# A change to a kernel

A Trainium2 kernel in raw Bass. Each change is traced through the code before it is run; then its result is given, and at the end why.

## The inputs

From the reference program:

~~~python
D_MODEL = 1024
BATCH = 1
SEQ = 512
DEPTH = 1
GRID_W = 64
CTX_LEN = 256
RMS_EPS = 1e-6
D_MIX = 2 * D_MODEL
HEAD_DIM = 64
SSD_WIDTH = D_MIX // 2
SSD_HEADS = SSD_WIDTH // HEAD_DIM
SSD_GROUPS = 4
SSD_HPG = SSD_HEADS // SSD_GROUPS
SSD_STATE = 128
SSD_CONV = 5
SSD_CHUNK = 128
SSD_CONV_DIM = SSD_WIDTH + 2 * SSD_GROUPS * SSD_STATE
HY_WIDTH = D_MIX - SSD_WIDTH
HY_HEADS = HY_WIDTH // HEAD_DIM
HY_ORDER = 2
HY_SHORT = 3
HY_EMB = 33
HY_BANDS = (HY_EMB - 1) // 2
HY_HIDDEN = 64
HY_TARGET = 1e-2
HY_FAST_DECAY = 0.3
HY_SLOW_DECAY = 1.5
HY_MAX_DECAY = math.log(HY_TARGET) / HY_FAST_DECAY
HY_MIN_DECAY = math.log(HY_TARGET) / HY_SLOW_DECAY
PEER_HEADS = 8
PEER_KEYS = 128
PEER_EXPERTS = PEER_KEYS * PEER_KEYS
PEER_TOPK = 16
PEER_DKEY = 256
PEER_BLOCK = 128
OFF_XBC = SSD_WIDTH
OFF_DT = OFF_XBC + SSD_CONV_DIM
OFF_HY = OFF_DT + 2 * SSD_HEADS
D_IN_PROJ = OFF_HY + (HY_ORDER + 1) * HY_WIDTH
DEPTH_2 = 2
N_EVEN = (DEPTH_2 + 1) // 2
N_ODD = DEPTH_2 // 2
def setup_inputs(seed=0):
    out = dict(first_inputs(seed))
    for name, value in second_inputs(seed + 1).items():
        if name != "x":
            out[name + "_2"] = value
    return out
def setup_inputs(seed=0):
    import zlib
    import numpy as np
    out = dict(_drawn_inputs(seed))
    spreads = {}
    factors = {'ssd_d': 2.803}
    for name, (base, spread) in spreads.items():
        noise = np.random.default_rng([zlib.crc32(name.encode()), seed]).standard_normal(out[name].shape)
        drawn = base * np.exp(spread * noise) if base else spread * noise
        out[name] = jnp.asarray(drawn.astype(out[name].dtype))
    for name, factor in factors.items():
        out[name] = (out[name] * factor).astype(out[name].dtype)
    return out
~~~

## The kernel

This version passes the check below. Parts that the changes do not touch are left out, as marked.

~~~python
import concourse.bass as bass
from concourse import mybir
from contextlib import ExitStack
import numpy as np
F32 = mybir.dt.float32
F32R = mybir.dt.float32r
U32 = mybir.dt.uint32
ALU = mybir.AluOpType
ACT = mybir.ActivationFunctionType
AX = mybir.AxisListType
NEG = -3.0e38
ALPHA = 4.0 ** 0.25
class Signals:
    def __init__(self, nc, ctx):
        self.nc, self.ctx = nc, ctx
        self.sems, self.place, self.n, self.dry = {}, {}, {}, True
    def sem(self, who):
        if who not in self.sems:
            self.sems[who] = self.ctx.enter_context(self.nc.semaphore("s_" + who))
        return self.sems[who]
    def on(self, who, *key):
        self.n[who] = self.n.get(who, 0) + 1
        self.mark(who, *key)
        return self.sem(who), 1
    def dma(self, who, *key):
        self.n[who] = self.n.get(who, 0) + 16
        self.mark(who, *key)
        return self.sem(who), 16
    def mark(self, who, *key):
        if key:
            now = (who, self.n.get(who, 0))
            assert (self.dry and self.place.get(key, now) == now) or self.place[key] == now, key
            self.place[key] = now
    def at(self, *key):
        if self.dry and key not in self.place:
            return None, 0
        who, n = self.place[key]
        return self.sem(who), n
    def last(self, who):
        return self.sem(who), self.n.get(who, 0)
# ... lines 41 to 43 left out
    def instruction(self, *args, **kw):
        return self
# ... lines 46 to 52 stand in the diff
    ("sinf", 2), ("hy_fb", 16), ("hy_norm", 8), ("norm2", 8), ("final_norm", 8), ("ln_g", 48), ("ln_b", 48),
    ("rg_cw", 16), ("rg_cb", 4), ("rg_ba", 4), ("rg_bx", 4), ("rg_lam", 4), ("ml_cw", 32), ("ml_cb", 8),
# ... lines 55 to 60 left out
    at, out = 0, {}
# ... lines 62 to 68 left out
def stream_order():
    out = [("w_mod", 0, 16), ("w_in", 0, 16), ("w_mod", 16, 32), ("w_in", 16, 32), ("w_out", 0, 16), ("wq", 0, 16),
           ("pu", 0, 128), ("pv", 0, 128)]
    out += [("f1i0", 0, 44), ("f1o0", 0, 22), ("ev", 0, 8), ("ev", 16, 8), *(("ev", 8 + i // 2 + 4 * (i % 2), 1) for i in range(8)), ("evo", 0, 8), ("f2i0", 0, 44), ("f2o0", 0, 22)]
    out += [("f1i1", 0, 44), ("f1o1", 0, 22), ("od", 0, 25), ("pause", 0, 3), ("odo", 0, 8), ("f2i1", 0, 44), ("f2o1", 0, 22)]
    return out
class Program:
    def __init__(self, nc, T, ctx):
        self.nc, self.T = nc, T
        self.S = Signals(nc, ctx)
        self.size = 53100
        self.at0 = (nc.sbuf_base + 63) // 64 * 64
        self.A = nc.alloc_sbuf_tensor_at("A", [128, self.size], F32, offset=self.at0)
        self.rounded = {}
        self.PS = [ctx.enter_context(nc.psum_tensor(f"ps{i}", [128, 512], F32)) for i in range(8)]
        self.top = 0
        self.st0 = self.al(1024 * RS)
        self.wr0 = self.al(2048 * RW)
        self.prm0 = self.al(NPRM)
        self.cst0 = self.al(NCST)
# ... lines 89 to 94 left out
        self.units = [(n, i + j) for n, i, m in stream_order() for j in range(m)]
        wq = max(u for u, x in enumerate(self.units) if x[0] == "wq")
        self.rest = self.units.index(("pause", 0))
        self.lo_of = ["g" if wq + RW < u <= wq + RW + UT or u == 16 else "v" for u in range(len(self.units))]
# ... lines 99 to 102 left out
        self.bank_of, self.before = {}, {}
# ... lines 104 to 109 left out
    def al(self, n):
        at = self.top
        self.top += (n + 7) // 8 * 8
        assert self.top <= self.size, (self.top, self.size)
        return at
    def v(self, at, n):
        return self.A[:, at:at + n]
    def vr(self, at, n):
        if (at, n) not in self.rounded:
            self.rounded[at, n] = self.nc.alloc_sbuf_tensor_at(f"r{len(self.rounded)}", [128, n], F32R, offset=self.at0 + 4 * at)
        return self.rounded[at, n][:, :]
    def prm(self, name, k=0, n=1):
        return self.v(self.prm0 + PRM[name][0] + k, n)
    def cst(self, name, k=0, n=None):
        at, m = CST[name]
        return self.v(self.cst0 + at + k, m if n is None else n)
    def H(self, k):
        return self.v(self.HX + 512 * k, 512)
# ... lines 128 to 131 left out
    def pair(self, at, nt, w=512):
# ... lines 133 to 145 left out
    def end(self, who, stage):
        self.S.mark(who, who, "end", stage)
    def after(self, e, who, stage):
        for o in "tvag":
            if o != who:
                e.wait_ge(*self.S.at(o, "end", stage))
    def take(self, who, K):
        c = self.cur[who]
        self.cur[who] = c + K
        return range(c // 8, (c + K) // 8)
    def load(self, s, u):
# ... lines 157 to 172 stand in the diff
    def weights_s(self, s, K):
        for u in self.take("s", K):
            self.load(s, u + RS)
    def weights_a(self, a, K):
        for u in self.take("a", K):
            self.hi(a, u + RW)
    def weights_v(self, v, K):
        for u in self.take("v", K):
            self.lo(v, "v", u + RW)
    def weights_g(self, g, K):
        for u in self.take("g", K):
            self.lo(g, "g", u + RW)
    def group(self, t, outs, rhss, K, *key, need=None, k0=0, first=True, final=True):
        S = self.S
        for k in range(k0, K):
            u, j = divmod(self.cur["t"], 8)
            self.cur["t"] += 1
            at = self.wr0 + 2048 * (u % RW)
            hi, lo = (self.vr(at + a, 1024)[:, 128 * j:128 * j + 128] for a in (0, 1024))
            if j == 0:
                t.wait_ge(*S.at("lo", u))
# ... lines 194 to 208 left out
    def part_hi(self, a, src, at, n, *key):
        a.activation(self.vr(at, n), src, ACT.Copy).then_inc(*self.S.on("a", *key))
    def part_lo(self, e, who, src, at, lo, n, *key):
        e.tensor_tensor(self.vr(lo, n), src, self.vr(at, n).bitcast(F32), ALU.subtract).then_inc(*self.S.on(who, *key))
    def rms_a(self, a, srcs, n, wk, tag, need):
        S = self.S
        for k, s in enumerate(srcs):
# ... lines 216 to 219 left out
            a.activation(self.v(wk + 512 * (k % 2), n), s, ACT.Square).then_inc(*S.on("a", "sq", tag, k))
    def rms_t(self, t, nt, n, wk, tag, b, mat="ones"):
        S = self.S
        for k in range(nt):
            t.wait_ge(*S.at("sq", tag, k))
            t.matmul(self.PS[b][:, 0:n], self.cst(mat), self.v(wk + 512 * (k % 2), n), start=k == 0, stop=k == nt - 1).then_inc(*S.on("t", "sqsum", tag, k))
    def rstd_v(self, v, nt, n, scale, eps, out, tag, b):
        S = self.S
# ... lines 228 to 230 left out
        S = self.S
# ... lines 232 to 234 left out
        S = self.S
        v.wait_ge(*S.at("root", tag))
        v.reciprocal(out, out).then_inc(*S.on("v", "rstd", tag))
    def apply_v(self, v, srcs, dsts, n, gains, r, tag, parts, shifted=True):
        S, nt = self.S, len(srcs)
# ... lines 240 to 247 left out
        S, nt = self.S, len(dsts)
# ... lines 249 to 251 left out
    def apply_a(self, a, dsts, n, shifts, tag, parts):
        S = self.S
        for k in range(len(dsts)):
            a.wait_ge(*S.at("scaled", tag, k))
            if shifts is not None:
                a.activation(dsts[k], dsts[k], ACT.Identity, bias=shifts[k], scale=1.0).then_inc(*S.on("a", "shifted", tag, k))
# ... lines 258 to 262 left out
    def norm_sums_g(self, g, tag, res, wk, mean):
        S = self.S
        q, d = self.v(wk, 512), self.v(wk + 1536, 512)
        if mean:
            g.wait_ge(*S.at(*res[1]))
            g.tensor_tensor(d, self.H(0), self.H(1), ALU.add).then_inc(*S.on("g"))
            for k in (2, 3):
                g.wait_ge(*S.at(*res[k]))
                g.wait_ge(*S.last("g"))
                g.tensor_tensor(d, d, self.H(k), ALU.add).then_inc(*S.on("g", "four", tag, k))
        for k in range(1, 7):
            if mean and k == 5:
                g.wait_ge(*S.at("four mean", tag))
                g.wait_ge(*S.at(*res[5]))
                g.tensor_tensor(d, self.H(4), self.H(5), ALU.add).then_inc(*S.on("g"))
            if mean and k == 6:
                g.wait_ge(*S.at(*res[6]))
                g.wait_ge(*S.last("g"))
                g.tensor_tensor(d, d, self.H(6), ALU.add).then_inc(*S.on("g", "sum", tag))
            g.wait_ge(*S.at("sq", tag, k))
            if k > 1:
                g.wait_ge(*S.at("sq sum", tag, k - 1))
            g.tensor_tensor(q, q, self.v(wk + 512 * (1 + k % 2), 512), ALU.add).then_inc(*S.on("g", "sq sum", tag, k))
    def norm_square_a(self, a, tag, k, need, wk):
        S = self.S
        a.wait_ge(*S.at(*need))
        if k >= 3:
            a.wait_ge(*S.at("sq sum", tag, k - 2))
# ... lines 291 to 294 left out
        S = self.S
# ... lines 296 to 298 left out
        S = self.S
# ... lines 300 to 306 left out
        S = self.S
# ... lines 308 to 314 left out
        S = self.S
# ... lines 316 to 330 left out
        S = self.S
# ... lines 332 to 335 left out
    def norm_apply_v(self, v, tag, last, dsts, gains, eps, banks, mean, parts):
        S = self.S
# ... lines 338 to 341 left out
        if mean:
# ... lines 343 to 348 left out
            v.wait_ge(*S.at("sq column", tag))
            v.wait_ge(*S.last("v"))
            v.scalar_tensor_tensor(out=var, in0=qcol[:, 0:4], scalar=1.0 / 1024, in1=nm, op0=ALU.mult, op1=ALU.add).then_inc(*S.on("v", "var", tag))
        else:
            v.wait_ge(*S.at("sq column", tag))
# ... lines 354 to 361 left out
        for k in range(8):
            if mean:
                v.wait_ge(*S.at("centred", tag, k))
            v.scalar_tensor_tensor(out=dsts[k], in0=self.H(k), scalar=gains[k], in1=self.PS[banks[2]][:, :], op0=ALU.mult, op1=ALU.mult).then_inc(*S.on("v", "scaled", tag, k))
# ... lines 366 to 370 left out
    def norm_apply_a(self, a, tag, dsts, shifts, parts):
        S = self.S
        for k in range(8):
# ... lines 374 to 377 left out
            if parts is not None:
                a.activation(self.vr(parts + 512 * k, 512), dsts[k], ACT.Identity, bias=shifts[k], scale=1.0).then_inc(*S.on("a"))
                a.wait_ge(*S.last("a"))
            a.activation(dsts[k], dsts[k], ACT.Identity, bias=shifts[k], scale=1.0).then_inc(*S.on("a", "whole", tag, k))
    def norm_parts_g(self, g, tag, dsts, parts):
        S = self.S
# ... lines 384 to 386 left out
    def group_pair(self, t, outs, rhs, keys, need):
        S = self.S
        u0 = self.cur["t"] // 8
        self.cur["t"] += 16
        for k in range(8):
            t.wait_ge(*S.at(*need[k]))
            for i in range(2):
                at = self.wr0 + 2048 * ((u0 + i) % RW)
                hi, lo = (self.vr(at + x, 1024)[:, 128 * k:128 * k + 128] for x in (0, 1024))
                if k == 0:
                    t.wait_ge(*S.at("lo", u0 + i))
# ... lines 398 to 405 left out
    def part_t(self, t, u, out, rhs, ks, *key, need=None, start=0, stop=7):
        S = self.S
        t.wait_ge(*S.at("lo", u))
        at = self.wr0 + 2048 * (u % RW)
        for k in ks:
            hi, lo = (self.vr(at + x, 1024)[:, 128 * (k % 8):128 * (k % 8) + 128] for x in (0, 1024))
# ... lines 412 to 421 left out
        S = self.S
# ... lines 423 to 425 left out
    def softplus_v(self, v, x, e, w, p, tag, parts=(0, 1, 2)):
        S = self.S
        on, last = S.on, S.last
# ... lines 429 to 450 left out
    def lay_first(self):
        self.top = self.base
        L = self.L1 = Area()
        L.CHX = self.al(4096)
        L.mark = self.top
        L.CHB, L.CHC = self.al(3072), self.al(2048)
        L.XTOK, L.BTOK, L.XDF, L.HS = self.al(6144), self.al(3072), self.al(4096), self.al(8192)
        L.WKB = self.al(2048)
        L.DT, L.AA, L.AC, L.DTE, L.ET, L.DW, L.S1, L.S2, L.S3 = (self.al(192) for _ in range(9))
        L.WDT = self.al(256)
        L.SCM, L.ROW, L.AL = self.al(16), self.al(1024), self.al(32)
        L.XN, L.XC, L.WK, L.SQ = L.HS, L.CHB, self.HX, L.HS
# ... lines 463 to 477 stand in the diff
                S.mark("t", "used", u)
        if k == 7:
# ... lines 480 to 503 stand in the diff
                               op0=ALU.add, op1=ALU.mult).then_inc(*S.on("v", "modcol", i))
    def pre_s(self, s):
        s.dma_start(self.v(self.prm0, NPRM), self.T["prm"]).then_inc(*self.S.dma("prm", "prm"))
        for u in range(RS):
            self.load(s, u)
        for n in range(4):
            self.weights_s(s, 32)
    def pre_t(self, t):
        S, L = self.S, self.L1
        t.wait_ge(*S.at("silu c"))
# ... lines 514 to 520 stand in the diff
                t.matmul(self.PS[0][:, :], self.cst("ones"), self.v(L.SQ, 512), start=True, stop=True).then_inc(*S.on("t", "sqsum", "x", 0))
                t.wait_ge(*S.at("squares", "ctx"))
                t.matmul(self.PS[1][:, 0:256], self.cst("ones"), self.v(L.SQ + 4096, 256), start=True, stop=True).then_inc(*S.on("t", "sqsum", "ctx", 0))
                for i in range(2):
# ... lines 525 to 531 stand in the diff
        self.end("t", "pre")
    def pre_a(self, a):
        S, L, T = self.S, self.L1, self.T
        a.dma_start(self.v(self.HX, 4096).rearrange("p (k t) -> p k t", k=8), T["xT"].rearrange("(k p) t -> p k t", p=128)).then_inc(*S.dma("x", "x"))
# ... lines 536 to 553 stand in the diff
            x = self.v(L.CHX + 512 * k, 512)
            a.wait_ge(*S.at("scaled", "x", k))
            a.activation(self.vr(L.XN + 512 * k, 512), x, ACT.Identity, bias=self.mod(0, k), scale=1.0).then_inc(*S.on("a"))
            a.wait_ge(*S.last("a"))
            a.activation(x, x, ACT.Identity, bias=self.mod(0, k), scale=1.0).then_inc(*S.on("a", "shifted", "x", k))
        for k in range(8):
            x, shift = self.v(L.BTOK + 256 * k, 256), self.v(self.MOD + 48 + k, 1)
            a.wait_ge(*S.at("scaled", "ctx", k))
            a.activation(self.vr(L.WKB + 256 * k, 256), x, ACT.Identity, bias=shift, scale=1.0).then_inc(*S.on("a"))
            a.wait_ge(*S.last("a"))
            a.activation(x, x, ACT.Identity, bias=shift, scale=1.0).then_inc(*S.on("a", "shifted", "ctx", k))
# ... lines 565 to 589 stand in the diff
            for i, at in ((0, 8), (1, 56)):
                v.scalar_tensor_tensor(out=self.v(self.COL + 8 * i + 4 * h, 4), in0=self.v(self.MOD + at + 4 * h, 4), scalar=1.0, in1=self.prm("norm1", 4 * h, 4),
                                       op0=ALU.add, op1=ALU.mult).then_inc(*S.on("v", "modcol half", i, h))
            v.wait_ge(*S.last("v"))
# ... lines 594 to 604 stand in the diff
            if k in (4, 6, 8):
                self.pre_lo_v(v, k - 2)
            if k == 5:
                self.weights_v(v, 8)
        for k in range(8):
            v.scalar_tensor_tensor(out=self.v(L.BTOK + 256 * k, 256), in0=self.v(L.XC + 256 * k, 256), scalar=self.col(1, k), in1=r2, op0=ALU.mult, op1=ALU.mult).then_inc(*S.on("v", "scaled", "ctx", k))
        self.end("v", "pre")
    def scaled_v(self, v, k, r1):
        S, L = self.S, self.L1
        v.scalar_tensor_tensor(out=self.v(L.CHX + 512 * k, 512), in0=self.H(k), scalar=self.col(0, k), in1=r1, op0=ALU.mult, op1=ALU.mult).then_inc(*S.on("v", "scaled", "x", k))
    def pre_lo_v(self, v, k):
        S, L = self.S, self.L1
        v.wait_ge(*S.at("shifted", "x", k))
        self.part_lo(v, "v", self.v(L.CHX + 512 * k, 512), L.XN + 512 * k, L.XN + 4096 + 512 * k, 512, "nlo", "x", k)
    def pre_g(self, g):
        S, L, T = self.S, self.L1, self.T
        g.dma_start(self.v(self.cst0, NCST), T["cst"]).then_inc(*S.dma("cst", "cst"))
        g.dma_start(self.v(L.XC, 2048).rearrange("p (k t) -> p k t", k=8), T["ctxT"].rearrange("(k p) t -> p k t", p=128)).then_inc(*S.dma("ctx", "ctx"))
        g.dma_start(self.v(L.WDT, 256), T["w_dt"]).then_inc(*S.dma("wdt", "wdt"))
        q = self.v(L.SQ + 4096, 256)
        for k in range(1, 8):
            g.wait_ge(*S.at("ctx sq", k))
            if k > 1:
                g.wait_ge(*S.last("g"))
            g.tensor_tensor(q, q, self.v(L.SQ + 4096 + 256 * k, 256), ALU.add).then_inc(*S.on("g"))
# ... lines 630 to 635 left out
        for k in range(8):
            g.wait_ge(*S.at("shifted", "ctx", k))
# ... lines 638 to 640 left out
        S, L = self.S, self.L1
# ... lines 642 to 645 left out
    def conv_t(self, t):
        S, L, PS = self.S, self.L1, self.PS
        u0 = self.cur["t"] // 8
        self.cur["t"] += 16
        xn, ctx = self.pair(L.XN, 8), lambda k: (self.vr(L.WKB + 256 * k, 256), self.vr(L.XDF + 2048 + 256 * k, 256))
        for rhs, name, b, n in ((xn, "x", 0, 512), (ctx, "ctx", 2, 256)):
            for k in range(8):
                t.wait_ge(*S.at("nlo", name, k))
                for i in range(2):
                    at = self.wr0 + 2048 * ((u0 + i) % RW)
                    hi, lo = (self.vr(at + x, 1024)[:, 128 * k:128 * k + 128] for x in (0, 1024))
                    if k == 0:
                        t.wait_ge(*S.at("lo", u0 + i))
                    xh, xl = rhs(k)
                    t.matmul(PS[b + i][:, 0:n], hi, xh, start=k == 0, stop=False)
                    t.matmul(PS[b + i][:, 0:n], hi, xl, start=False, stop=False)
                    m = t.matmul(PS[b + i][:, 0:n], lo, xh, start=False, stop=k == 7)
                    if k == 7 and b == 2:
                        m.then_inc(*S.on("t", "used", u0 + i))
# ... lines 665 to 671 stand in the diff
        m.then_inc(*S.on("t", "dt"))
        self.totok_t(t, 0)
        for o in range(2, 16):
            outs, rhss = [PS[o % 2][:, 0:512]], [xn]
            if o < 12:
                outs, rhss = outs + [PS[2 + o % 2][:, 0:256]], rhss + [ctx]
# ... lines 678 to 692 left out
        L = self.L1
# ... lines 694 to 699 left out
        S = self.S
# ... lines 701 to 713 left out
        S, L = self.S, self.L1
        b, b2 = 4 + 2 * (o % 2), 5 + 2 * (o % 2)
        dst, w, at = (L.XTOK, 1024, 128 * o) if o < 8 else (L.BTOK, 512, 128 * (o - 8))
# ... lines 717 to 720 left out
    def conv_v(self, v):
        S, L, PS = self.S, self.L1, self.PS
# ... lines 723 to 730 left out
        for o in range(16):
            self.weights_v(v, 8)
            if o == 14:
# ... lines 734 to 737 left out
                v.tensor_tensor(self.v(L.DTE, 192), PS[5][:, 0:192], self.v(L.AC, 192), ALU.subtract).then_inc(*S.on("v", "to end"))
# ... lines 739 to 744 left out
            v.tensor_scalar(self.v(ab, n), self.v(pb, n), self.prm("ssd_cw", o), self.prm("ssd_cb", o), ALU.mult, ALU.add).then_inc(*S.on("v"))
# ... lines 746 to 752 left out
            if o == 1:
                v.wait_ge(*S.at("dt"))
                v.tensor_tensor(d3, PS[7][:, 0:192].rearrange("p (c h) -> p c h", c=6), row6(self.prm("dt_bias", 0, 32)), ALU.add).then_inc(*S.on("v", "dt biased"))
# ... lines 756 to 763 left out
    def conv_a(self, a):
        S, L, PS = self.S, self.L1, self.PS
# ... lines 766 to 768 left out
        for o in range(16):
# ... lines 770 to 775 left out
            a.activation(self.v(pb + 2, 512), PS[o % 2][:, 0:512], ACT.Copy).then_inc(*S.on("a"))
            if o < 12:
                a.activation(self.v(pb + 518, 256), PS[2 + o % 2][:, 0:256], ACT.Copy).then_inc(*S.on("a"))
# ... lines 779 to 806 left out
    def states_g(self, g):
        S, L = self.S, self.L1
# ... lines 809 to 812 left out
        for n, (d, c) in enumerate(self.WALK):
            if n >= 2:
                g.wait_ge(*S.at("state mm", n - 2))
            g.tensor_tensor(self.v(L.WKB + 1024 * (n % 2), 1024).rearrange("p (h q) -> p h q", h=16),
                            self.v(L.XTOK + 1024 * c, 1024).rearrange("p (h q) -> p h q", h=16),
                            self.v(L.DW + 32 * c + 16 * d, 16).unsqueeze(2).to_broadcast([128, 16, 64]), ALU.mult).then_inc(*S.on("g", "xw", n))
        self.end("g", "states")
        for c in (2, 1):
            x = self.v(L.XTOK + 1024 * c, 1024).rearrange("p (h q) -> p h q", h=16)
            g.wait_ge(*S.at("xdf", c))
            g.tensor_tensor(x, x, self.v(L.DT + 32 * c + 16, 16).unsqueeze(2).to_broadcast([128, 16, 64]), ALU.mult).then_inc(*S.on("g", "xd", c))
    def states_t(self, t):
        S, L = self.S, self.L1
        t.wait_ge(*S.at("conv in", 15))
        for n, (d, c) in enumerate(self.WALK):
# ... lines 828 to 834 left out
            for g in range(3 * n, 3 * n + 3) if n < 8 else ():
                if g == 16:
                    t.wait_ge(*S.at("modrow", 4))
                self.modmm_t(t, 4 + g // 8, 6 + g // 8 % 2, range(g % 8, g % 8 + 1))
            if n in (5, 7):
                self.modtr_t(t, (n + 3) // 2, 4 + (n + 3) // 2 % 2)
        self.end("t", "states")
# ... lines 842 to 849 stand in the diff
            for q in range(2):
                o, ps = self.v(dst + 512 * q, 512), self.PS[2 * (n % 2) + q][:, :]
# ... lines 852 to 856 left out
                e = self.v(L.ET + 32 * c + 16 * d + 8 * q, 8).unsqueeze(2).to_broadcast([128, 8, 64])
# ... lines 858 to 862 left out
            S.mark("v", "state", n)
            if n in (3, 6, 8):
# ... lines 865 to 870 stand in the diff
        for h in range(16):
            a.activation(self.v(dst + 1024 * c + 64 * h, 64), self.v(L.XTOK + 1024 * c + 64 * h, 64), ACT.Copy, scale=self.v(L.DT + 32 * c + 16 * d + h, 1)).then_inc(*self.S.on("a"))
        self.S.mark("a", key, c)
# ... lines 874 to 887 stand in the diff
            self.weights_s(s, 32)
    def prod_s(self, s):
        S, L = self.S, self.L1
# ... lines 891 to 901 left out
    def prod_t(self, t):
        S, L, PS = self.S, self.L1, self.PS
        for o in range(8):
            g = o // 2
            if o < 5 and o != 1:
                t.wait_ge(*S.at("modrow", 6 + o))
                self.modmm_t(t, 7 + o, 6)
            if o < 6:
                if o:
                    t.wait_ge(*S.at("modset", 5 + o))
                self.modtr_t(t, 6 + o, 7)
            if o % 2 == 0:
                if g:
                    t.wait_ge(*S.at("cbm", g - 1))
                else:
                    t.wait_ge(*S.at("state", 9))
                    t.wait_ge(*S.at("modset", 5))
# ... lines 919 to 921 left out
            for h in (2 * o, 2 * o + 1):
                for d in range(2):
                    n = 2 * h + d
                    if n == 3:
                        t.wait_ge(*S.at("modrow", 7))
                        self.modmm_t(t, 8, 6)
# ... lines 928 to 930 left out
                    for c in range(4):
                        m = t.matmul(PS[3 + n % 3][:, 128 * c:128 * c + 128], self.v(L.AA + 32 * c + 16 * d + h, 1).to_broadcast([128, 128]),
                                     self.cst(("triF", "triB")[d]), start=True, stop=True)
                    m.then_inc(*S.on("t", "sums", n))
# ... lines 935 to 940 stand in the diff
        if hh == 0 and o >= 2:
# ... lines 942 to 956 left out
    def prod_a(self, a):
        S, L, PS = self.S, self.L1, self.PS
# ... lines 959 to 966 stand in the diff
                if n >= 4:
                    a.wait_ge(*S.at("products", n // 2 - 2))
# ... lines 969 to 974 stand in the diff
            if k == 6:
                a.wait_ge(*S.at("queries", 31))
            self.part_hi(a, self.v(L.XR[k], 512), L.XN2 + 512 * k, 512, "xn hi", k)
    def prod_v(self, v):
        S, L, PS = self.S, self.L1, self.PS
# ... lines 980 to 987 stand in the diff
            if o % 2 == 0:
                v.wait_ge(*S.at("cb", g))
# ... lines 990 to 992 left out
                for d in range(2):
                    cb = self.v(L.WKB + 1024 * (g % 2) + 512 * d, 512).rearrange("p (c t) -> p c t", c=4)
                    v.tensor_tensor(cb, PS[2][:, :].rearrange("p (c t) -> p c t", c=4),
                                    self.cst(("triF", "triB")[d]).unsqueeze(1).to_broadcast([128, 4, 128]), ALU.mult).then_inc(*S.on("v", "cbm d", g, d))
                S.mark("v", "cbm", g)
            for h in (2 * o, 2 * o + 1):
                for d in range(2):
# ... lines 1000 to 1004 left out
                    for c in range(4):
# ... lines 1006 to 1011 stand in the diff
                if h and h % 2 == 0:
# ... lines 1013 to 1023 left out
    def y_v(self, v, o):
        S, L = self.S, self.L1
        y = self.v(L.CHX + 512 * o, 512)
        v.wait_ge(*S.at("products", 2 * o + 1))
        v.scalar_tensor_tensor(out=y, in0=y, scalar=self.prm("ssd_d", o), in1=self.PS[o % 2][:, :], op0=ALU.mult, op1=ALU.add).then_inc(*S.on("v", "y", o))
    def prod_g(self, g):
        S, L = self.S, self.L1
# ... lines 1031 to 1047 left out
        S, L = self.S, self.L1
        for o in range(8):
            self.weights_s(s, 8)
    def gate_lo(self, e, who, k):
        S, L = self.S, self.L1
        e.wait_ge(*S.at("xn hi", k))
# ... lines 1054 to 1059 left out
        S, L, PS = self.S, self.L1, self.PS
# ... lines 1061 to 1076 left out
        S, L, PS = self.S, self.L1, self.PS
# ... lines 1078 to 1097 left out
        S, L = self.S, self.L1
# ... lines 1099 to 1114 left out
    def gate_scale_v(self, v, q):
        S, L = self.S, self.L1
        v.wait_ge(*S.at("rstd", ("ssd", q)))
        for i in (2 * q, 2 * q + 1):
            y = self.v(L.CHX + 512 * i, 512)
            v.scalar_tensor_tensor(out=y, in0=y, scalar=self.prm("ssd_norm", i), in1=self.gate_r(q), op0=ALU.mult, op1=ALU.mult).then_inc(*S.on("v"))
# ... lines 1121 to 1126 left out
        L = self.L2 = Area()
        L.OS, L.HF, L.YF = self.L1.CHX, self.L1.mark, self.L1.mark + 4096
        L.VC, L.UT = self.al(4096), self.al(4096)
        L.WK, L.XP = self.al(1028), self.al(2048)
        L.TB, L.KW, L.M, L.H2 = self.al(8192), self.al(2048), self.al(1536), self.al(512)
        L.DEC, L.W3 = self.HX, self.HX + 2048
        L.ZP, L.W12 = L.KW, L.KW + 1536
        L.h, L.kk = self.A[0:64, L.KW + 1024:L.KW + 1536], self.A[0:64, L.KW + 512:L.KW + 1024]
        L.hs = [self.A[0:64, L.H2:L.H2 + 512], self.A[0:64, L.W3 + 1536:L.W3 + 2048]]
        L.a, L.b, L.sm = (self.A[0:64, L.W3 + 512 * i:L.W3 + 512 * i + 512] for i in range(3))
        L.KWS, L.SQ = (L.OS, L.KW), L.OS + 2048
        L.ST = self.al(64)
# ... lines 1139 to 1144 left out
        L.norm = (0, 1, 2, 3)
        L.parts = [(L.HF + 512 * k, L.TB + 512 * k) for k in range(8)]
# ... lines 1147 to 1153 left out
        S, L = self.S, self.L2
# ... lines 1155 to 1158 left out
        S, L = self.S, self.L2
# ... lines 1160 to 1174 left out
        S, L = self.S, self.L2
# ... lines 1176 to 1178 left out
        S, L, T = self.S, self.L2, self.T
# ... lines 1180 to 1185 left out
        S, L, PS = self.S, self.L2, self.PS
# ... lines 1187 to 1199 left out
        S, L = self.S, self.L2
# ... lines 1201 to 1211 left out
        S, L = self.S, self.L2
# ... lines 1213 to 1216 left out
        S, L = self.S, self.L2
# ... lines 1218 to 1252 left out
        S, L, T = self.S, self.L2, self.T
# ... lines 1254 to 1268 left out
        S, L, T = self.S, self.L2, self.T
# ... lines 1270 to 1279 left out
        S, L = self.S, self.L2
# ... lines 1281 to 1287 left out
        S, L = self.S, self.L2
# ... lines 1289 to 1297 left out
        ps = self.bank_t(t, "fil", r, 8)
        t.matmul(ps[0:1, :], self.A[0:64, hh:hh + 1], L.a, start=True, stop=True).then_inc(*S.on("t", "fil", r, 8))
    def sums_v(self, v, r):
        S, L = self.S, self.L2
# ... lines 1302 to 1306 left out
        S, L = self.S, self.L2
# ... lines 1308 to 1323 left out
        S, L = self.S, self.L2
# ... lines 1325 to 1341 left out
        S, L = self.S, self.L2
# ... lines 1343 to 1350 left out
        S, L = self.S, self.L2
# ... lines 1352 to 1376 left out
        S, L = self.S, self.L2
# ... lines 1378 to 1388 left out
        S, L = self.S, self.L2
# ... lines 1390 to 1399 left out
        S, L = self.S, self.L2
# ... lines 1401 to 1413 left out
        S, L = self.S, self.L2
# ... lines 1415 to 1432 left out
        S, L = self.S, self.L2
# ... lines 1434 to 1441 left out
        S, L = self.S, self.L2
        ps = self.bank_t(t, "ut", o)
# ... lines 1444 to 1448 left out
        S, L = self.S, self.L2
# ... lines 1450 to 1454 left out
        S, L = self.S, self.L2
# ... lines 1456 to 1460 left out
        S, L = self.S, self.L2
# ... lines 1462 to 1468 left out
        S, L = self.S, self.L2
        ps = self.bank_t(t, "spread", o)
# ... lines 1471 to 1477 left out
        S, L = self.S, self.L2
# ... lines 1479 to 1481 left out
        S, L = self.S, self.L2
# ... lines 1483 to 1486 left out
        S, L = self.S, self.L2
# ... lines 1488 to 1492 left out
        S, L = self.S, self.L2
# ... lines 1494 to 1501 left out
        S, L = self.S, self.L2
# ... lines 1503 to 1507 left out
        S, L, T = self.S, self.L2, self.T
# ... lines 1509 to 1520 left out
        ps = self.bank_t(t, "wo", o) if ks[0] == 0 else self.ps("wo", o)
# ... lines 1522 to 1524 left out
        return tuple(self.vr(at, 512) for at in self.L2.parts[k])
    def long_t(self, t):
        S, L = self.S, self.L2
# ... lines 1528 to 1575 left out
        S, L = self.S, self.L2
# ... lines 1577 to 1615 left out
        S, L = self.S, self.L2
# ... lines 1617 to 1656 left out
        S, L = self.S, self.L2
# ... lines 1658 to 1672 left out
        L = self.L3 = Area()
        L.HN = self.HR
        self.top = L.HN + 8192
        L.XT, L.ROWS, L.ACC = self.al(1024), self.al(6144), self.al(1024)
        L.DOT, L.COEF, L.GATE, L.IDX = (self.al(128) for _ in range(4))
        L.SP = self.al(4 * NT)
        shared = self.top
        L.ET = self.al(3 * NT)
        mark = self.top
        L.QT, L.SK, L.SC0, L.S2 = self.al(8192), self.al(256), self.al(4096), self.al(1024)
        L.V16, L.IF, L.I16 = self.al(1024), self.al(1024), self.al(128)
        L.SV, L.EG, L.GG = (self.al(256) for _ in range(3))
# ... lines 1685 to 1865 left out
    def topk_v(self, v):
# ... lines 1867 to 1888 left out
        for tt in range(4):
            v.wait_ge(*last("v"))
            v4 = self.v(L.V16 + 256 * tt, 256).rearrange("p (h s k) -> p h s k", h=8, s=2)
            c4 = self.v(L.CA, 2048).rearrange("p (h a b) -> p h a b", h=8, a=16)
# ... lines 1893 to 2065 left out
    def prepare_a(self, a, c):
        S = self.S
        if 0 <= c < 128:
            ac, hi, lo = self.act_parts(c)
# ... lines 2070 to 2073 left out
    def prepare_g(self, g, c):
        S = self.S
        if 0 <= c < 128:
            ac, hi, lo = self.act_parts(c)
# ... lines 2078 to 2517 left out
    def even_a(self, a):
# ... lines 2519 to 2531 left out
        for n in range(8):
            a.wait_ge(*S.at("rg", n))
            a.activation(self.v((L.R, L.I)[n // 4] + 512 * (n % 4), 512), self.ps("rg", n)[:, :], ACT.Sigmoid,
                         bias=self.prm(("rg_ba", "rg_bx")[n // 4], n % 4), scale=1.0).then_inc(*on("a", "out", "rg", n))
# ... lines 2536 to 3629 left out
def blocks(w):
    K, N = w.shape
    a = w.reshape(K // 128, 128, N // 128, 128).transpose(2, 0, 1, 3)
    return units(a.reshape(-1, 128, 128))
def units(a):
# ... lines 3635 to 3668 left out
def lay_out(I):
# ... lines 3670 to 3673 left out
    P = {
# ... lines 3675 to 3690 left out
    prm = np.concatenate([P[n] for n, _ in PRM_COLS], 1)
# ... lines 3692 to 3739 left out
~~~

## The check

Each version is built for the chip and then run in the instruction-level simulator with its race detector on. The run must end, and the outputs must be finite and agree with the reference within bounds. A version can fail by a data race, a semaphore race, a deadlock, NaN or inf, wrong values, a read of memory that it has not written, or a refusal by the build. The simulator fills memory that was never written with NaN and refuses most reads of bytes that still belong to an earlier tile.

## Change 1, to the kernel above

~~~diff
--- before.py
+++ after.py
@@ -46,7 +46,6 @@
 class Area:
     pass
 RS, RW = 3, 3
-RAW = ("w_mod",)
 PRM_COLS = [
     ("c", 8), ("cctx", 8), ("b_mod", 48), ("norm1", 8), ("ssd_cw", 80), ("ssd_cb", 16), ("a_log", 32),
     ("dt_bias", 32), ("ssd_d", 8), ("ssd_norm", 8), ("hy_sw", 72), ("hy_sb", 24), ("hy_b1", 1), ("hy_b2", 1),
@@ -157,16 +156,19 @@
         if u < len(self.units) and self.units[u][0] != "pause":
             name, i = self.units[u]
             if u >= RS and self.units[u - RS][0] != "pause":
-                s.wait_ge(*self.S.at("used" if self.units[u - RS][0] in RAW else "lo", u - RS))
+                s.wait_ge(*self.S.at("used" if self.raw(u - RS) else "lo", u - RS))
             s.dma_start(self.v(self.st0 + 1024 * (u % RS), 1024), self.T[name][i]).then_inc(*self.S.dma(f"st{u % RS}", "load", u))
+    def raw(self, u):
+        name, i = self.units[u]
+        return name == "w_mod" and 16 <= i < 28
     def hi(self, a, u):
-        if u < len(self.units) and self.units[u][0] not in RAW + ("pause",):
+        if u < len(self.units) and self.units[u][0] != "pause" and not self.raw(u):
             a.wait_ge(*self.S.at("load", u))
             if u >= RW and self.units[u - RW][0] != "pause":
                 a.wait_ge(*self.S.at("used", u - RW))
             a.activation(self.vr(self.wr0 + 2048 * (u % RW), 1024), self.v(self.st0 + 1024 * (u % RS), 1024), ACT.Copy).then_inc(*self.S.on("a", "hi", u))
     def lo(self, e, who, u):
-        if u < len(self.units) and self.units[u][0] not in RAW + ("pause",) and self.lo_of[u] == who:
+        if u < len(self.units) and self.units[u][0] != "pause" and not self.raw(u) and self.lo_of[u] == who:
             at = self.wr0 + 2048 * (u % RW)
             e.wait_ge(*self.S.at("hi", u))
             e.tensor_tensor(self.vr(at + 1024, 1024), self.v(self.st0 + 1024 * (u % RS), 1024), self.vr(at, 1024).bitcast(F32), ALU.subtract).then_inc(*self.S.on(who, "lo", u))
@@ -463,15 +465,26 @@
         self.top = L.mark
         L.XN2 = self.al(8192)
         self.top = L.AL + 32
+        L.SC4 = self.al(32)
         L.XR = [L.BTOK + 512 * k for k in range(6)] + [self.al(512), L.ROW]
+    def modrows(self, n):
+        return 2 if 4 <= n < 7 else 4
     def modmm_t(self, t, n, b, ks=range(8)):
         S, L = self.S, self.L1
         for k in ks:
             u, j = divmod(self.cur["t"], 8)
             self.cur["t"] += 4
-            if j == 0:
-                t.wait_ge(*S.at("load", u))
-            m = t.matmul(self.PS[b][0:2, :], self.v(L.SCM + 2 * k, 2), self.v(self.st0 + 1024 * (u % RS) + 128 * j, 512), start=k == 0, stop=k == 7)
+            if self.raw(u):
+                if j == 0:
+                    t.wait_ge(*S.at("load", u))
+                m = t.matmul(self.PS[b][0:2, :], self.v(L.SCM + 2 * k, 2), self.v(self.st0 + 1024 * (u % RS) + 128 * j, 512), start=k == 0, stop=k == 7)
+            else:
+                if j == 0:
+                    t.wait_ge(*S.at("lo", u))
+                    t.wait_ge(*S.at("c parts"))
+                hi, lo = (self.vr(self.wr0 + 2048 * (u % RW) + x, 1024)[:, 128 * j:128 * j + 512] for x in (0, 1024))
+                t.matmul(self.PS[b][0:4, :], self.vr(L.SC4, 32)[:, 4 * k:4 * k + 4], hi, start=k == 0, stop=False)
+                m = t.matmul(self.PS[b][0:4, :], self.vr(L.SC4, 32)[:, 4 * k:4 * k + 4], lo, start=False, stop=k == 7)
             if j == 4 or k == ks[-1]:
                 m.then_inc(*S.on("t"))
             if j == 4:
@@ -480,24 +493,33 @@
             S.mark("t", "modmm", n)
     def modtr_t(self, t, n, b):
         S, L = self.S, self.L1
+        R = self.modrows(n)
         t.wait_ge(*S.at("modrow", n))
         for o in range(4):
             at = L.ROW + 512 * (n % 2) + 128 * o
-            m = t.transpose(self.PS[b][:, 2 * o:2 * o + 2], self.A[0:2, at:at + 128], self.A[0:2, self.cst0:self.cst0 + 2])
+            m = t.transpose(self.PS[b][:, R * o:R * o + R], self.A[0:R, at:at + 128], self.A[0:R, self.cst0:self.cst0 + R])
         m.then_inc(*S.on("t", "modtr", n))
     def modrow_v(self, v, n, b):
         S, L = self.S, self.L1
+        R = self.modrows(n)
         v.wait_ge(*S.at("modmm", n))
         if n >= 2:
             v.wait_ge(*S.at("modtr", n - 2))
         at = L.ROW + 512 * (n % 2)
-        v.tensor_copy(self.A[0:2, at:at + 512], self.PS[b][0:2, :]).then_inc(*S.on("v", "modrow", n))
+        v.tensor_copy(self.A[0:R, at:at + 512], self.PS[b][0:R, :]).then_inc(*S.on("v", "modrow", n))
     def modset_v(self, v, n, b):
         S = self.S
+        R = self.modrows(n)
         v.wait_ge(*S.at("modtr", n))
         m3 = self.v(self.MOD, 96).rearrange("p (a o) -> p o a", a=2)[:, 4 * n:4 * n + 4, :]
-        v.tensor_tensor(m3, self.PS[b][:, 0:8].rearrange("p (o a) -> p o a", a=2),
-                        self.prm("b_mod", 4 * n, 4).unsqueeze(2).to_broadcast([128, 4, 2]), ALU.add).then_inc(*S.on("v", "modset", n))
+        ps = self.PS[b][:, 0:4 * R].rearrange("p (o a) -> p o a", a=R)
+        bias = self.prm("b_mod", 4 * n, 4).unsqueeze(2).to_broadcast([128, 4, 2])
+        if R == 2:
+            v.tensor_tensor(m3, ps, bias, ALU.add).then_inc(*S.on("v", "modset", n))
+        else:
+            v.tensor_tensor(m3, ps[:, :, 2:4], bias, ALU.add).then_inc(*S.on("v"))
+            v.wait_ge(*S.last("v"))
+            v.tensor_tensor(m3, m3, ps[:, :, 0:2], ALU.add).then_inc(*S.on("v", "modset", n))
     def modcol_v(self, v, i, at, name):
         S = self.S
         v.scalar_tensor_tensor(out=self.v(self.COL + 8 * i, 8), in0=self.v(self.MOD + at, 8), scalar=1.0, in1=self.prm(name, 0, 8),
@@ -514,7 +536,7 @@
         for n in range(4):
             if n >= 2:
                 t.wait_ge(*S.at("modrow", n - 2))
-            self.modmm_t(t, n, 2 + n % 2, range(6) if n == 3 else range(8))
+            self.modmm_t(t, n, 2 + n % 2, range(4) if n == 3 else range(8))
             if n == 2:
                 t.wait_ge(*S.at("cst"))
                 t.wait_ge(*S.at("squares", "x"))
@@ -525,7 +547,7 @@
                     self.modtr_t(t, i, 4 + i)
         t.wait_ge(*S.at("modset", 0))
         self.modtr_t(t, 2, 4)
-        self.modmm_t(t, 3, 3, range(6, 8))
+        self.modmm_t(t, 3, 3, range(4, 8))
         t.wait_ge(*S.at("modset", 1))
         self.modtr_t(t, 3, 5)
         self.warm_t(t, 6, 2)
@@ -536,18 +558,24 @@
         a.wait_ge(*S.at("prm"))
         pc = self.prm("c", 0, 16).rearrange("p (a k) -> p k a", a=2)
         a.activation(self.v(L.SCM, 16).rearrange("p (k a) -> p k a", a=2), pc, ACT.Silu).then_inc(*S.on("a", "silu c"))
+        c4 = self.vr(L.SC4, 32).rearrange("p (k r) -> p k r", r=4)
+        a.wait_ge(*S.last("a"))
+        a.activation(c4[:, :, 0:2], self.v(L.SCM, 16).rearrange("p (k a) -> p k a", a=2), ACT.Copy).then_inc(*S.on("a", "c upper"))
         a.activation(self.v(L.AL, 32), self.prm("a_log", 0, 32), ACT.Exp).then_inc(*S.on("a", "a exp"))
-        a.wait_ge(*S.at("x"))
-        for k in range(8):
-            a.activation(self.v(L.SQ + 512 * k, 512), self.H(k), ACT.Square).then_inc(*S.on("a", "x sq", k))
-        a.wait_ge(*S.at("ctx"))
-        for k in range(8):
-            a.activation(self.v(L.SQ + 4096 + 256 * k, 256), self.v(L.XC + 256 * k, 256), ACT.Square).then_inc(*S.on("a", "ctx sq", k))
+        for u in range(RW):
+            self.hi(a, u)
+        for c in range(13):
+            self.weights_a(a, 8)
+            if c == 4:
+                a.wait_ge(*S.at("x"))
+            for k in range(2 * c - 8, 2 * c - 6) if 4 <= c < 8 else ():
+                a.activation(self.v(L.SQ + 512 * k, 512), self.H(k), ACT.Square).then_inc(*S.on("a", "x sq", k))
+            if c == 8:
+                a.wait_ge(*S.at("ctx"))
+            for k in range(4 * c - 32, 4 * c - 28) if 8 <= c < 10 else ():
+                a.activation(self.v(L.SQ + 4096 + 256 * k, 256), self.v(L.XC + 256 * k, 256), ACT.Square).then_inc(*S.on("a", "ctx sq", k))
         self.rstd_a(a, self.v(L.XTOK + 1024, 512), "x")
         self.rstd_a(a, self.v(L.XTOK + 2560, 256), "ctx")
-        for n in range(3):
-            self.weights_a(a, 32)
-        self.weights_a(a, 8)
         for k in range(8):
             if k in (1, 3):
                 self.weights_a(a, 16 if k == 1 else 8)
@@ -565,25 +593,35 @@
         self.end("a", "pre")
     def pre_v(self, v):
         S, L = self.S, self.L1
+        c4 = self.vr(L.SC4, 32).rearrange("p (k r) -> p k r", r=4)
+        v.wait_ge(*S.at("c upper"))
+        v.tensor_tensor(c4[:, :, 2:4], self.v(L.SCM, 16).rearrange("p (k a) -> p k a", a=2), c4[:, :, 0:2].bitcast(F32), ALU.subtract).then_inc(*S.on("v", "c parts"))
+        for u in range(RW):
+            self.lo(v, "v", u)
         q = self.v(L.SQ, 512)
-        for k in range(1, 8):
-            v.wait_ge(*S.at("x sq", k))
-            if k > 1:
-                v.wait_ge(*S.last("v"))
-            v.tensor_tensor(q, q, self.v(L.SQ + 512 * k, 512), ALU.add).then_inc(*S.on("v"))
-        S.mark("v", "squares", "x")
         r1, r2 = self.v(L.XTOK + 1024, 512), self.v(L.XTOK + 2560, 256)
-        for n in range(2):
-            self.modrow_v(v, n, 2 + n)
+        for c in range(12):
+            self.weights_v(v, 8)
+            if c in (3, 7):
+                self.modrow_v(v, c // 4, 2 + c // 4)
+            for k in range(max(2 * c - 8, 1), 2 * c - 6) if 4 <= c < 8 else ():
+                v.wait_ge(*S.at("x sq", k))
+                if k > 1:
+                    v.wait_ge(*S.last("v"))
+                v.tensor_tensor(q, q, self.v(L.SQ + 512 * k, 512), ALU.add).then_inc(*S.on("v"))
+            if c == 7:
+                S.mark("v", "squares", "x")
         self.rstd_v(v, 1, 512, 1.0 / 1024, 1e-6, r1, "x", 0)
         self.rstd_v(v, 1, 256, 1.0 / 1024, 1e-6, r2, "ctx", 1)
         for n in range(2):
             self.modset_v(v, n, 4 + n)
+        self.modrow_v(v, 2, 2)
+        self.weights_v(v, 8)
         self.rstd_v2(v, r1, "x")
         xn = [self.v(L.CHX + 512 * k, 512) for k in range(8)]
         for h in range(2):
-            self.modrow_v(v, 2 + h, 2 + h)
             if h:
+                self.modrow_v(v, 3, 3)
                 self.scaled_v(v, 2, r1)
             self.modset_v(v, 2 + h, 4 + h)
             v.wait_ge(*S.last("v"))
@@ -594,11 +632,9 @@
             if h == 0:
                 for k in range(2):
                     self.scaled_v(v, k, r1)
-        for n in range(3):
-            self.weights_v(v, 32)
         self.pre_lo_v(v, 0)
         self.rstd_v2(v, r2, "ctx")
-        self.weights_v(v, 24)
+        self.weights_v(v, 16)
         for k in range(3, 9):
             if k < 8:
                 self.scaled_v(v, k, r1)
@@ -665,7 +701,7 @@
                         S.mark("t", "proj", i)
             t.wait_ge(*S.at("wdt"))
             t.wait_ge(*S.at("shifted", name, 7))
-            for tt in range(4) if b == 0 else (4, 5):
+            for tt in (0, 1) if b == 0 else (2, 3, 4, 5):
                 for k in range(8):
                     x = self.v(L.CHX + 512 * k + 128 * tt, 128) if tt < 4 else self.v(L.BTOK + 256 * k + 128 * (tt - 4), 128)
                     m = t.matmul(PS[7][:, 32 * tt:32 * tt + 32], x, self.v(L.WDT + 32 * k, 32), start=k == 0, stop=k == 7)
@@ -842,8 +878,7 @@
     def states_v(self, v):
         S, L = self.S, self.L1
         self.after(v, "v", "conv")
-        for n in range(3):
-            self.weights_v(v, 32)
+        self.weights_v(v, 72)
         for n, (d, c) in enumerate(self.WALK):
             dst = self.state_after(d, c)
             before = None if n % 5 == 0 else self.state_after(*self.WALK[n - 1])
@@ -865,6 +900,7 @@
                 self.modrow_v(v, {3: 4, 6: 5, 8: 6}[n], {3: 6, 6: 7, 8: 6}[n])
             if n in (7, 9):
                 self.modset_v(v, (n + 1) // 2, 4 + (n + 1) // 2 % 2)
+        self.weights_v(v, 24)
         self.end("v", "states")
     def scaled_tokens_a(self, a, dst, c, d, key):
         L = self.L1
@@ -874,14 +910,14 @@
     def states_a(self, a):
         S, L = self.S, self.L1
         self.after(a, "a", "conv")
-        for n in range(3):
-            self.weights_a(a, 32)
+        self.weights_a(a, 72)
         for c in (0, 3, 2, 1):
             self.scaled_tokens_a(a, L.XDF, c, 0, "xdf")
         for c, n in ((0, 2), (3, 7)):
             a.wait_ge(*S.at("xw", n))
             a.wait_ge(*S.last("a"))
             self.scaled_tokens_a(a, L.XTOK, c, 1, "xd")
+        self.weights_a(a, 24)
         self.end("a", "states")
     def states_s(self, s):
         for n in range(3):
@@ -935,6 +971,8 @@
                 if h:
                     self.products_t(t, h - 1)
         self.products_t(t, 15)
+    def row_ahead(self, n):
+        return 2 <= n < 6 or (8 <= n < 20 and n % 4 < 3)
     def products_t(self, t, h):
         S, L, PS = self.S, self.L1, self.PS
         o, hh = h // 2, h % 2
@@ -959,8 +997,8 @@
         self.after(a, "a", "states")
         a.activation(self.stat(4)[:, 0:1], self.cst("one1"), ACT.Exp).then_inc(*S.on("a"))
         for o in range(8):
-            if o < 5:
-                self.weights_a(a, 32)
+            if o < 5 and o != 1:
+                self.weights_a(a, 8 if o else 32)
             for n in range(4 * o, 4 * o + 4):
                 ea, dm = self.v(L.WK + 512 * (n % 4), 512), self.v(L.WK + 2048 + 512 * (n % 4), 512)
                 a.wait_ge(*S.at("sums", n))
@@ -969,6 +1007,8 @@
                 a.activation(ea, PS[3 + n % 3][:, :], ACT.Exp).then_inc(*S.on("a", "decay", n))
                 a.wait_ge(*S.at("decay min", n))
                 a.activation(dm, dm, ACT.Exp).then_inc(*S.on("a", "decay exp", n))
+                if self.row_ahead(n):
+                    self.weights_a(a, 8)
         a.wait_ge(*S.at("cb", 3))
         for k in range(8):
             a.wait_ge(*S.at("xn back", k))
@@ -980,8 +1020,9 @@
         self.after(v, "v", "states")
         for o in range(8):
             g = o // 2
+            if o < 5 and o != 1:
+                self.weights_v(v, 8 if o else 32)
             if o < 5:
-                self.weights_v(v, 32)
                 self.modrow_v(v, 7 + o, 6)
             if o < 6:
                 self.modset_v(v, 6 + o, 7)
@@ -1006,6 +1047,8 @@
                         v.tensor_scalar(self.v(dm + 128 * c, 128), PS[3 + n % 3][:, 128 * c:128 * c + 128], self.v(L.AC + 32 * c + 16 * d + h, 1), 0.0,
                                         ALU.subtract, ALU.min).then_inc(*S.on("v"))
                     S.mark("v", "decay min", n)
+                    if self.row_ahead(n):
+                        self.weights_v(v, 8)
                     if d:
                         v.wait_ge(*S.at("decay exp", n))
                         v.tensor_tensor(self.v(dm, 512), self.v(dm, 512), self.v(L.WKB + 1024 * (g % 2) + 512, 512), ALU.mult).then_inc(*S.on("v", "weights", n))
~~~

### Trace

1. Hunks in order.
- `RAW` is dropped. `raw(u)` is true only for `w_mod` 16..27. `load`, `hi` and `lo` switch on it (staging slots u%3, `wr0` slots u%3).
- `L.SC4` takes 32 words after `L.AL`, so `XR[6]` moves up by 32.
- `modmm_t` gains a split F32R path with four output rows. `modtr_t`, `modrow_v` and `modset_v` use R = 2 or 4.
- `pre_t` splits `modmm` 3 at k=4. `pre_a` and `pre_v` build SC4, take units 0..2 and interleave weights with the squares.
- `conv_t` moves dt tiles 2 and 3 from the x half to the ctx half (PS[7], `L.CHX`).
- `states_*` splits 96 into 72 + 24. `prod_*` spreads its weights through `row_ahead`.

2. Unit numbers. `w_mod` 0..15 are u=0..15, `w_in` 0..15 are u=16..31, and `w_mod` 16..47 are u=32..63. Each `modmm` covers 8·4/8 = 4 units, so n=0..3 use u=0..15, n=4..6 use u=32..43 and n=7..11 use u=44..63. Raw units 32..43 match `modrows` 2 for n=4..6 exactly.

3. Cursor totals. `pre_a`: 13·8+16+8 = 128 (before: 96+8+24 = 128). `pre_v`: 96+8+16+8 = 128 (before: 96+24+8). States: 72+24 = 96. Prod: 32 at o=0, 8 each at o=2,3,4, and `row_ahead` true for n=2..5, 8,9,10, 12,13,14, 16,17,18, which is 13·8 = 104. The sum is 160 = 5·32. All counts agree.

4. Does the start deadlock? A takes hi 0..2 and V lo 0..2. hi 3 needs `used` 0, which T gives in `modmm` 0. V's c=3 does lo 6 (needs used 3), then `modrow` 0, whose `modmm` 0 ends at unit 3. c=7 does lo 10 (used 7), then `modrow` 1, whose `modmm` ends at unit 7. T's `modmm` 2 waits only `modrow` 0. V's c=11 does lo 14, needing used 11, and T has issued units 8..11 before it waits on the squares. `squares x` is marked at c=7, after k=6,7. This part closes.

5. Middle of pre. T waits for squares of ctx; A produces them at c=8 and 9, before hi 13. T then issues `modtr` 0 and 1, and `modmm` 3 for k=0..3, units 12 and 13, with lo 12 and 13 done. A's c=12 does hi 15 on used 12. V meanwhile does `rstd_v`, `modset` 0 and 1, `modrow` 2, then lo 15. T waits `modset` 0, does `modtr` 2, then units 14 and 15. `modrow` 3 follows lo 15 in V's order. With the old k=6 split T would have needed unit 14 earlier; k=4 avoids any cycle. A's `rstd_a` stands behind hi 15, which needs no V root. Closed.

6. Are SC4's bytes written before T reads? A writes `c4[:, :, 0:2]` under `vr(L.SC4, 32)`. V waits `c upper`, writes columns 2:4 and increments `c parts`; T waits for it before the first use. A's increment precedes V's, so both halves are covered. All operands are F32R under the `vr` name. `hi` starts at 128j with j 0 or 4 and spans 512, inside 1024. The output is 512 fp32, one bank. Rows 0,1 give c_hi·(w_hi+w_lo), rows 2,3 give c_lo·(w_hi+w_lo), and their sum is the product.

7. Four-row transpose. `PS[b][:, 4o:4o+4]` covers columns 0..15; the identity slice is `A[0:4, cst0:cst0+4]`, the same corner as the 2×2 one. Whether the table there is a full identity is in left-out lines, though `cst` blocks are 128 wide in their printed matmul uses. `modset_v` writes m3 from 2:4 plus bias, waits `last("v")`, then adds 0:2. Each instruction has one PSUM input, which the PSUM page of the Trainium skill permits. The mark sits on the second instruction. Closed.

8. Raw/nonraw borders. hi 44 waits used 41, a raw unit marked by T; slot 2's last split weights were unit 29, read earlier in T's order. T's states cover units 32..43 for n<8, and A and V take 44..46 at the stage end. `load(44)` waits used 41 since `raw(41)`. Closed. Does V's or A's 72 skip anything? 35..43 are all raw, so nothing is issued.

9. Prod. o=0: A does hi 47..50, hi 50 on used 47 from `modmm` 7. T's n==3 `modmm` 8 needs 48..51. Unit 51 comes at n=2: V issues lo 51 after `decay min` 2, A issues hi 51 after `decay exp` 2 on used 48, and T gives used 48 inside `modmm` 8, which waits only `modrow` 7, issued at V's head of o=0. n=3,4,5 bring 52, 53, 54. Head of o=2 brings 55 on used 52, given by T's `modmm` 9 at its own head; T gets there through products 2, whose V inputs are n≤5. o=3 gives 59 on used 56, o=4 gives 63 on used 60, and n=18 does hi 66 on used 63. V and A take each unit at the same n. No cycle. `prod_s` is left out, so its interleaving is unseen.

10. conv_t: tiles 2 and 3 read `L.CHX + 512k + 128tt` after the ctx loop, where `used` is incremented and `proj` marked. Formerly all four x tiles preceded that increment in T's order. Who could write `CHX` after `proj` 0 or 1 and before `dt`? `y_v` shows that `CHX+512·o` later holds conv output, so some conv instruction overwrites it. V waits `dt` only at `o == 1`, after its taps. Whether the o=0 write waits `dt` lies in left-out lines 746 to 752 or 779 to 806. The printed lines show neither that write nor its wait, so this stays an open question. The PS[7] side is sound: `dt` is incremented after all six tiles, so V's read at PS[7][:, 0:192] covers them. `shifted x 7` was awaited in the x half and holds for the later tiles.

11. Space. SC4 adds 32 words; the total cannot be formed and the growth is small. SC4 lies between `AL` and `XR[6]`, and no printed buffer covers it up to `modmm` 11.

12. Weighing. Counts, unit borders, pre order and prod order all close. The riskiest new access is the late CHX read of dt tiles 2 and 3; if the o=0 conv output is written without a wait on `dt`, it is a data race. The printed write of SC4 is closed by `t.wait_ge(*S.at("c parts"))`. No printed line gives a fault, so the forecast is a pass, held with moderate confidence because of the CHX question.

Verdict before the run: it passes the check (chance of passing: 58 in 100).

### Result

The version passed the check. It also gave the right result on a Trainium2 chip.

## Why change 1 passed

A near version read memory that it had not written, or went out of bounds:

~~~text
RuntimeError: Attempt to read data for sbuf tensor r1_51 (id: 8) accessed memory that's potentially conflicting with
  - r49_99 (line 118, 
~~~

From that version to this one:

~~~diff
--- before.py
+++ after.py
@@ -483,7 +483,7 @@
                     t.wait_ge(*S.at("lo", u))
                     t.wait_ge(*S.at("c parts"))
-                at = self.wr0 + 2048 * (u % RW) + 128 * j
-                t.matmul(self.PS[b][0:4, :], self.vr(L.SC4, 32)[:, 4 * k:4 * k + 4], self.vr(at, 512), start=k == 0, stop=False)
-                m = t.matmul(self.PS[b][0:4, :], self.vr(L.SC4, 32)[:, 4 * k:4 * k + 4], self.vr(at + 1024, 512), start=False, stop=k == 7)
+                hi, lo = (self.vr(self.wr0 + 2048 * (u % RW) + x, 1024)[:, 128 * j:128 * j + 512] for x in (0, 1024))
+                t.matmul(self.PS[b][0:4, :], self.vr(L.SC4, 32)[:, 4 * k:4 * k + 4], hi, start=k == 0, stop=False)
+                m = t.matmul(self.PS[b][0:4, :], self.vr(L.SC4, 32)[:, 4 * k:4 * k + 4], lo, start=False, stop=k == 7)
             if j == 4 or k == ks[-1]:
                 m.then_inc(*S.on("t"))
~~~

The place where it could most easily have broken is the new split path in `modmm_t`. `hi` and `lo` write the rounded weights as `self.vr(at, 1024)` and `self.vr(at + 1024, 1024)`, and `vr` makes a separate `alloc_sbuf_tensor_at` tensor for every `(at, n)` pair. The passing version reads `self.vr(self.wr0 + 2048 * (u % RW) + x, 1024)[:, 128 * j:128 * j + 512]`, which is a slice of the tensor that was written. `group` in the unchanged code does the same.

The near version read `self.vr(at, 512)` and `self.vr(at + 1024, 512)`, so the 512-wide keys made further tensors over the same bytes. Its run was refused: a read of `r1_51` "accessed memory that's potentially conflicting with" `r49_99`. The message is cut off and does not map either name to an address. That they are a 1024-wide and a 512-wide handle over one weight slot is likely. The rule on overlapping handles comes from the message and from `vr`.

`SC4` keeps the rule too: its writers and reader all use `self.vr(L.SC4, 32)`. The wait on `c parts` covers both halves, since `c upper` precedes it, and the wait on `lo` covers the weights.

The trace in hindsight. The forecast was right. Step 6 came nearest: it noted the slice "inside 1024" and the `vr` name, but did not say that the `(at, n)` key must equal the writer's.
- Step 4, "`modmm` 2 waits only `modrow` 0": it also waits `lo` 8..11 and `c parts`. V issues those `lo` at c=5..8, so the step still closes.
- Step 9, "waits only `modrow` 7": `modmm` 8 also waits `lo` 48..51 and `c parts`; the order given for hi 51 and lo 51 still closes.
- Step 5, "k=4 avoids any cycle": the k=6 split would need `lo` 14, which V issues at c=11 on used 11; the printed lines show no cycle there (not run).

Steps 7, 9 and 10 leaned on left-out lines: the identity corner, `prod_s` and the `CHX` writer. The passing run reports no fault in any of them.

To carry over. When a new read goes through a helper that allocates a tensor per `(at, n)`, check that it asks for the same pair as the writer and slices that, instead of making a narrower handle over the same bytes.
